# A change to a kernel

A Trainium2 kernel in Tile. Each change is traced through the code before it is run; then its result is given, and at the end why.

## The inputs

From the reference program:

~~~python
D_MODEL = 2048
BATCH = 1
SEQ = 512
DEPTH = 1
DEC_BATCH = 8
DEC_SEQ = 1
PAST_LEN = 2048
PAGE_SIZE = 128
N_META = 16
HG_WIDTH = D_MODEL // 2
AT_WIDTH = D_MODEL - HG_WIDTH
HG_DK = 128
HG_DV = 128
HG_HEADS = HG_WIDTH // HG_DV
HG_KW = HG_HEADS * HG_DK
AT_DQK = 64
AT_DV = 2 * AT_DQK
AT_HEADS = AT_WIDTH // AT_DV
AT_QKW = AT_HEADS * 2 * AT_DQK
N_BUCKETS = 32
MAX_DISTANCE = 128
MAX_EXACT = N_BUCKETS // 2
CHUNK = 64
Q_BLOCK = 128
RMS_EPS = 1e-6
NEG_INF = -1e30
PROJ_WIDTHS = [HG_KW, HG_KW, HG_WIDTH, HG_WIDTH, AT_QKW, AT_QKW, AT_WIDTH, AT_WIDTH]
D_IN = sum(PROJ_WIDTHS)
SPLIT_OFFSETS = [int(v) for v in np.cumsum(PROJ_WIDTHS)[:-1]]
kernel_name = "hymba_hgrn2_diffattn_decode_step"
_drawn_inputs = setup_inputs
def setup_inputs(seed: int = 0) -> dict:
    key = jax.random.key(seed)
    ks = jax.random.split(key, 16)
    n_pages = PAST_LEN // PAGE_SIZE
    n_phys = (5 * DEC_BATCH * n_pages + 3) // 4
    perm = jax.random.permutation(ks[5], n_phys)[:DEC_BATCH * n_pages]
    page_table = perm.reshape(DEC_BATCH, n_pages).astype(jnp.int32)
    f32 = jnp.float32
    return {
        "x_prompt": jax.random.normal(ks[0], (BATCH, SEQ, D_MODEL), f32),
        "x_sample": jax.random.normal(ks[1], (DEC_BATCH, DEC_SEQ, D_MODEL), f32),
        "cache_k": jax.random.normal(ks[2], (DEPTH, n_phys, PAGE_SIZE, AT_HEADS, 2 * AT_DQK), f32),
        "cache_v": jax.random.normal(ks[3], (DEPTH, n_phys, PAGE_SIZE, AT_HEADS, AT_DV), f32),
        "state_hgrn": 0.3 * jax.random.normal(ks[4], (DEPTH, DEC_BATCH, HG_HEADS, HG_DK, HG_DV), f32),
        "page_table": page_table,
        "meta_tokens": jax.random.normal(ks[6], (N_META, D_MODEL), f32),
        "rel_bias": 0.1 * jax.random.normal(ks[7], (N_BUCKETS, AT_HEADS), f32),
        "hgrn_lb": 0.1 * jax.random.normal(ks[8], (DEPTH + 1, HG_KW), f32),
        "norm_g": 1.0 + 0.02 * jax.random.normal(ks[9], (DEPTH, D_MODEL), f32),
        "w_in": jax.random.normal(ks[10], (DEPTH, D_MODEL, D_IN), f32) * D_MODEL ** -0.5,
        "hgrn_norm_g": 1.0 + 0.02 * jax.random.normal(ks[11], (DEPTH, HG_DV), f32),
        "diff_norm_g": 1.0 + 0.02 * jax.random.normal(ks[12], (DEPTH, AT_DV), f32),
        "diff_lambda": 0.1 * jax.random.normal(ks[13], (DEPTH, 4, AT_DQK), f32),
        "w_out": jax.random.normal(ks[14], (DEPTH, D_MODEL, D_MODEL), f32) * D_MODEL ** -0.5,
        "final_norm_g": 1.0 + 0.02 * jax.random.normal(ks[15], (D_MODEL,), f32),
    }
def setup_inputs(seed=0):
    import zlib
    import numpy as np
    out = dict(_drawn_inputs(seed))
    spreads = {}
    factors = {'rel_bias': 2.863,
     'hgrn_norm_g': 6.319,
     'diff_norm_g': 8.0,
     'diff_lambda': 8.0,
     'final_norm_g': 2.722}
    for name, (base, spread) in spreads.items():
        noise = np.random.default_rng([zlib.crc32(name.encode()), seed]).standard_normal(out[name].shape)
        drawn = base * np.exp(spread * noise) if base else spread * noise
        out[name] = __import__('jax').numpy.asarray(drawn.astype(out[name].dtype))
    for name, factor in factors.items():
        out[name] = (out[name] * factor).astype(out[name].dtype)
    return out
~~~

## The kernel

This version passes the check below. Parts that the changes do not touch are left out, as marked.

~~~python
import math
from contextlib import ExitStack
import numpy as np
import concourse.bass as bass
import concourse.tile as tile
from concourse import mybir
from concourse._compat import with_exitstack
F32 = mybir.dt.float32
F32R = mybir.dt.float32r
U32 = mybir.dt.uint32
I32 = mybir.dt.int32
AF = mybir.ActivationFunctionType
ALU = mybir.AluOpType
AX = mybir.AxisListType
P = 128
D = 2048
KC = D // P
# ... lines 18 to 27 stand in the diff
CHUNK = 64
EPS = 1e-6
NEG = -1e30
LAM_INIT = 0.8 - 0.6 * math.exp(-0.3 * 0)
W = 656
def rel_bucket(n):
    n = np.maximum(n, 0)
    nl = np.maximum(n, 16).astype(np.float32)
    large = 16 + (np.log(nl / np.float32(16)) / np.float32(math.log(128 / 16)) * np.float32(16)).astype(np.int32)
    return np.where(n < 16, n, np.minimum(large, 31))
def shape_constants():
# ... lines 39 to 49 stand in the diff
    far = np.full(P, rel_bucket(np.array(129)))
    near = rel_bucket(P - np.arange(P))
    new = np.zeros(P, np.int64)
# ... lines 53 to 60 stand in the diff
    def __init__(self, eng, clock, name):
        self.eng, self.clock, self.name = eng, clock, name
    def __getattr__(self, op):
        f = getattr(self.eng, op)
        def call(*a, **k):
            r = f(*a, **k)
            ap = a[0] if a else k["out"]
            if op == "tensor_reduce":
                ap = a[1]
            n = ap.free_size()
            if self.name == "pe":
# ... lines 72 to 77 stand in the diff
            return r
        return call
# ... lines 80 to 82 left out
def layer_kernel(ctx: ExitStack, tc: tile.TileContext, A):
    nc = tc.nc
    PSUM = bass.MemoryType.PSUM
    cp = ctx.enter_context(tc.tile_pool(name="const", bufs=1))
    big = ctx.enter_context(tc.tile_pool(name="big", bufs=1))
    wp = ctx.enter_context(tc.tile_pool(name="wp", bufs=2))
    mp = ctx.enter_context(tc.tile_pool(name="mp", bufs=1))
    sm = ctx.enter_context(tc.tile_pool(name="sm", bufs=2))
    psd = ctx.enter_context(tc.tile_pool(name="psd", bufs=3, space=PSUM))
    pst = ctx.enter_context(tc.tile_pool(name="pst", bufs=2, space=PSUM))
# ... lines 93 to 101 stand in the diff
        return pst.tile([P, 512], F32, name=name, tag="tp")
    def sc(name):
# ... lines 104 to 140 stand in the diff
    LEAD = 3
    def win(o):
# ... lines 143 to 149 stand in the diff
        blocks.append((f"ak{h}", win(AK + h), hk_))
    for h in range(H):
        blocks.append((f"av{h}", win(AV + h), hk_))
# ... lines 153 to 164 left out
    NB = len(blocks)
    raws, parts, psums = {}, {}, {}
    def load_raw(i):
        b, z = divmod(i, 2)
        if b < NB:
            raws[i] = wp.tile([P, KC // 2, P], F32, name="raw", tag="raw", bufs=3)
            load(out=raws[i], in_=blocks[b][1][z * D // 2:(z + 1) * D // 2, :].rearrange("(k p) n -> p k n", p=P))
    def split(u):
        if u >= NB * NG:
            return
        b, g = divmod(u, NG)
        i, z = divmod(u, NG // 2)
        raw = raws[i][:, z * GK:(z + 1) * GK, :]
        hi = wp.tile([P, GK, P], F32R, name="hi", tag="hi", bufs=4)
        lo = wp.tile([P, GK, P], F32R, name="lo", tag="lo", bufs=4)
        S.copy(hi, raw)
        (V if lo_on_dve(b, g) else G).tensor_tensor(lo, raw, hi.bitcast(F32), op=ALU.subtract)
        parts[u] = (hi, lo)
        if z == NG // 2 - 1:
# ... lines 184 to 239 stand in the diff
    lb = cp.tile([P, H], F32, name="lb")
    lb1 = cp.tile([P, H], F32, name="lb1")
    bm = cp.tile([P, 3, H], F32, name="bm")
    bdec = cp.tile([P, NPG, 2 * H], F32, name="bdec")
# ... lines 244 to 250 stand in the diff
        S.activation(dsum, dsum, AF.Exp)
        V.tensor_tensor(nlam, dsum[:, 1:2], dsum[:, 0:1], op=ALU.subtract)
# ... lines 253 to 259 stand in the diff
        V.tensor_tensor(lbm, lbe[:, 0, :], lbe[:, 1, :], op=ALU.add)
        V.reciprocal(lbm, lbm)
        V.tensor_tensor(lb, lbe[:, 0, :], lbm, op=ALU.mult)
        V.tensor_scalar(lb1, lb, -1.0, 1.0, op0=ALU.mult, op1=ALU.add)
        brow = hw.tile([H, W], F32, name="brow", tag="brow")
        for c0, c1 in ((0, 512), (512, W)):
# ... lines 266 to 268 left out
        load(out=rowd, in_=brow)
# ... lines 270 to 272 left out
        for i in range(3):
            T.matmul(t[:, i * H:(i + 1) * H], oh[:, OF + i * P:OF + (i + 1) * P], relb, start=True, stop=True)
        V.tensor_copy(bm.rearrange("p m h -> p (m h)"), t[:, :3 * H])
        for c in range(2):
# ... lines 277 to 282 stand in the diff
    mid = ctx.enter_context(ExitStack())
    hw = mid.enter_context(tc.tile_pool(name="hw", bufs=1))
    aq = mp.tile([P, H, CQ], F32, name="aq")
    ak = [None] * H
    hgm = [None] * H
    akS = cp.tile([P, NS, H], F32, name="akS")
    avS = cp.tile([P, NS, H], F32, name="avS")
# ... lines 290 to 298 left out
    slot = [0]
    flags = {}
# ... lines 301 to 303 left out
        flags[name] = slot[0]
    def spawn(gen, *after):
        threads.append([gen, list(after), 0])
# ... lines 307 to 318 left out
        return ran
    def fill():
# ... lines 321 to 338 stand in the diff
        while len(loaded) < min(upto, len(steps)):
            kind, s, g = steps[len(loaded)]
# ... lines 341 to 343 left out
            i = s * NPG + g
            t = pg.tile([P, H * P], F32, name="pgt", tag="pg", bufs=NPB)
# ... lines 346 to 351 stand in the diff
            return False
# ... lines 353 to 365 stand in the diff
                spawn(softmax_dec(s), "snew")
        else:
# ... lines 368 to 379 stand in the diff
        load_pages(i + 1 + AHEAD)
        return True
# ... lines 382 to 384 left out
        V.tensor_tensor(scp, scp, bdec, op=ALU.add)
# ... lines 386 to 394 left out
        t2 = tp("t_mb")
# ... lines 396 to 402 left out
        t3 = tp("t_sum")
# ... lines 404 to 407 left out
        c1 = cf.rearrange("p (h c) -> p h c", c=2)[:, :, 1]
        V.tensor_scalar(c1, c1, nlam, None, op0=ALU.mult)
# ... lines 410 to 414 left out
        ws[s] = w
# ... lines 416 to 423 left out
    def decode_q():
        for b in range(2):
            qs = hw.tile([NS, 512], F32, name="qs", tag="t3", bufs=2)
# ... lines 427 to 433 stand in the diff
        yield
    def decode_snew():
# ... lines 436 to 446 left out
    def to_tok(src, h, name, tag, dst, dst_s):
        t = tp("t_" + name)
# ... lines 449 to 468 stand in the diff
            sq = hw.tile([P, 512], F32, name="sq", tag="t6")[:, :n]
        S.activation(sq, o, AF.Square)
# ... lines 471 to 474 left out
        S.activation(sq, sq, AF.Exp, scale=-0.5)
        yield
        fill()
        V.scalar_tensor_tensor(o, o, g, sq, op0=ALU.mult, op1=ALU.mult)
    avs = {}
    def attn_head(h):
        av = avs[h]
# ... lines 482 to 505 stand in the diff
    def attn():
        live = {}
        for n in range(4 * H + 3):
            h, j = divmod(n, 4)
            if n < 4 * H and j == 0:
                if f"head{h}" not in flags or flags[f"head{h}"] >= slot[0]:
                    yield f"head{h}"
                head = heads[h]
            i3, i2, i1 = live.get(n - 3), live.get(n - 2), live.get(n - 1)
# ... lines 515 to 523 stand in the diff
                    spawn(norm_chain(aq[:, a["h"], 0:SEQ], SEQ, gat, "ra"), f"attn{a['h']}")
                del live[n - 3]
            if i2:
                a, jj = i2["head"], i2["j"]
                L2 = (jj + 1) * P
                t = tp("t_w")
# ... lines 530 to 576 stand in the diff
        return hw.tile([P, CK], F32, name=n, tag=tag, bufs=bufs)
# ... lines 578 to 612 stand in the diff
        vkm = sm.tile([NM, 2, P], F32, name="vkm", bufs=1)
        S.copy(vkm.rearrange("p a d -> p (a d)"), t[:NM, P:3 * P])
        vtok = hw.tile([P, 4, P], F32, name="hvtok", tag="t5", bufs=2)
        S.copy(vtok.rearrange("p j d -> p (j d)"), vt)
        yield
        sd = pg.tile([P, NS, P], F32, name="sd", tag="pg", bufs=NPB)
        load(out=sd, in_=A["state_hgrn"][0, :, h].rearrange("s k v -> k s v"))
        vb = pg.tile([P, NS, P], F32, name="vb", tag="pg", bufs=NPB)
# ... lines 621 to 627 stand in the diff
        S.copy(ktok.rearrange("p j d -> p (j d)"), kt)
        st = sm.tile([P, P], F32, name="st", tag="st", bufs=5)
        S.copy(st, t[:, 0:P])
        yield f"hq{h}"
# ... lines 632 to 639 stand in the diff
                am, s0, s1, jj = prev
                op = psv.tile([P, 512], F32, name="ho", tag="pv")
                T.matmul(op[:, :P], vtok[:, jj, :], am, start=True, stop=False)
                q0 = jj * P
# ... lines 644 to 652 stand in the diff
            if prev:
                S.copy(o[:, jj * P:(jj + 1) * P], op[:, :P])
            prev = None
# ... lines 656 to 662 stand in the diff
                st = sm.tile([P, P], F32, name="st", tag="st", bufs=5)
                V.scalar_tensor_tensor(st, s1, eb[:, q0 + P - 1:q0 + P], u1[:, :P], op0=ALU.mult, op1=ALU.add)
                prev = (am, s0, s1, j)
            if j == 0:
# ... lines 667 to 676 stand in the diff
                S.copy(oSh[:, h, :], t[:, 0:NS])
            yield
        flag(f"hgrn{h}")
        yield from norm_chain(o[:, 0:SEQ], SEQ, ghg, "rh")
# ... lines 681 to 687 stand in the diff
        flag(name)
        if kind == "aq":
            evac(ps, aq[:, h, :], name)
            if h == H - 1:
                spawn(decode_q(), name)
# ... lines 693 to 699 stand in the diff
        elif kind == "av":
            avs[h] = hw.tile([P, CK], F32, name="av", tag="t0", bufs=1)
# ... lines 702 to 711 left out
        elif kind == "hi":
            hvs[h] = tl("hv", "t3", 2)
            evac(ps, hvs[h], name)
# ... lines 715 to 751 stand in the diff
        for o, g, gs, k0 in ((oSh.rearrange("p h s -> p (h s)"), ghg, gSh, 0), (oSa.rearrange("p s h -> p (s h)"), gat, gSa, H)):
            sq = sm.tile([P, NS * H], F32, name="sqs", bufs=1)
# ... lines 754 to 763 stand in the diff
    QW = D // NQ
# ... lines 765 to 809 left out
    def out_end(p):
# ... lines 811 to 833 left out
        else:
            V.tensor_scalar(xsm[0], xsm[0], r[:NS, 2:3], None, op0=ALU.mult)
            V.tensor_scalar(xsm[1][:, 0:QW], xsm[1][:, 0:QW], r[:NS, 2:3], None, op0=ALU.mult)
            V.scalar_tensor_tensor(xsm[1][:, QW:], xsm[1][:, QW:], r[:NS, 2:3], gl[:NS], op0=ALU.mult, op1=ALU.mult)
# ... lines 838 to 844 stand in the diff
            while any(f"hnorm{h}" not in flags for h in range(H)):
# ... lines 846 to 878 left out
    last = {}
    for ins in list(nc.cur_bb.bb.instructions):
        e = ins.engine
        if e in last:
            tc.add_manual_dep(ins, last[e].name, mybir.DependencyInfo(mybir.DependencyClass.NoSync, mybir.DependencyReason.DATA),
                              reason="order of issue")
        last[e] = ins
# ... lines 886 to 906 left out
~~~

## The check

Each version is built for the chip and then run in the instruction-level simulator with its race detector on. The run must end, and the outputs must be finite and agree with the reference within bounds. A version can fail by a data race, a semaphore race, a deadlock, NaN or inf, wrong values, a read of memory that it has not written, or a refusal by the build. The simulator fills memory that was never written with NaN and refuses most reads of bytes that still belong to an earlier tile. Tile gives a tile its slot at its first write; tiles of one tag take their slots in the order in which the code first writes them, while other ready work may be reordered; a deadlock over slots is found when the kernel is built.

## Change 1, to the kernel above

~~~diff
--- before.py
+++ after.py
@@ -18,10 +18,11 @@
 SEQ = 512
 NS = 8
 NM = 16
+CK = NM + SEQ + NS
+CQ = SEQ + NS
 S0 = SEQ
-M0 = SEQ + NS
-CQ = SEQ + NS
-CK = SEQ + NS + NM
+K0 = NM + SEQ
+NKEY = NM + SEQ
 H = 8
 NPG = 16
 NPHYS = 160
@@ -39,11 +40,11 @@
     ident = np.eye(P, dtype=np.float32)
     t = np.arange(P)
     pair = ((t[:, None] // CHUNK == t[None, :] // CHUNK) & (t[:, None] <= t[None, :])).astype(np.float32)
-    ones = np.ones((P, P), np.float32)
     scan = np.ones((P, CK), np.float32)
-    scan[:, 0:SEQ:CHUNK] = 0.0
-    scan[:, S0:M0 + 1] = 0.0
-    cst = np.concatenate([ident, pair, ones, scan], axis=1)
+    scan[:, 0] = 0.0
+    scan[:, NM:K0:CHUNK] = 0.0
+    scan[:, K0:] = 0.0
+    cst = np.concatenate([ident, pair, scan], axis=1)
     x = np.arange(W)
     dist = 400 - np.where(x < 528, x, x - W)
     strip = np.where(dist >= 0, rel_bucket(dist), 32)
@@ -53,8 +54,6 @@
     cols = np.concatenate([strip, far, near, new])
     oh = (np.arange(33)[:, None] == cols[None, :]).astype(np.float32)
     return cst, oh
-CI, CP_, CO, CS = 0, P, 2 * P, 3 * P
-NCST = 3 * P + CK
 OF = W
 NOH = W + 3 * P
 class Counted:
@@ -72,6 +71,8 @@
                 t = 0.11 if op == "transpose" else n * (1 if ap_dtype(a[1]) == F32R else 4) / 2400 + 0.004
             elif self.name == "dve":
                 t = 0.065 + n / 960 + (0.06 if op in ("scalar_tensor_tensor", "tensor_tensor_reduce") else 0)
+            elif self.name == "act":
+                t = 0.18 + n / 1400
             else:
                 t = 0.0
             self.clock[self.name] += t
@@ -93,9 +94,13 @@
     pss = ctx.enter_context(tc.tile_pool(name="pss", bufs=2, space=PSUM))
     psv = ctx.enter_context(tc.tile_pool(name="psv", bufs=1, space=PSUM))
     dr = ctx.enter_context(tc.tile_pool(name="dr", bufs=1, space=bass.MemoryType.DRAM))
-    clock = {"pe": 0.0, "dve": 0.0}
-    V, S, G, T = Counted(nc.vector, clock, "dve"), nc.scalar, nc.gpsimd, Counted(nc.tensor, clock, "pe")
+    clock = {"pe": 0.0, "dve": 0.0, "act": 0.0}
+    V, G, T = Counted(nc.vector, clock, "dve"), nc.gpsimd, Counted(nc.tensor, clock, "pe")
     load, store = nc.sync.dma_start, nc.scalar.dma_start
+    class Act(Counted):
+        def __getattr__(self, op):
+            return getattr(self.eng, op) if op == "preload_act_table_set" else Counted.__getattr__(self, op)
+    S = Act(nc.scalar, clock, "act")
     EXPLN = "natural_log_exp_and_others"
     S.preload_act_table_set(EXPLN)
     def tp(name):
@@ -104,37 +109,29 @@
         return pss.tile([P, 512], F32, name=name, tag="sc")
     pre = ctx.enter_context(ExitStack())
     hw = pre.enter_context(tc.tile_pool(name="pre", bufs=1))
-    cst = cp.tile([P, NCST], F32, name="cst")
-    x_src = [[(0, P, A["x_prompt"][0, j * P:(j + 1) * P, :])] for j in range(4)]
-    x_src.append([(0, NS, A["x_sample"][:, 0, :]), (NS, NM, A["meta_tokens"])])
-    xn = [P, P, P, P, NS + NM]
-    xs = []
-    for j in (4, 0, 1, 2, 3):
-        t = hw.tile([P, D], F32, name=f"x{j}", tag=f"L{j}")
-        xs.append(t)
-        for (r0, n, s_) in x_src[j]:
-            load(out=t[r0:r0 + n, :], in_=s_)
+    ident = cp.tile([P, P], F32, name="ident")
+    load(out=ident, in_=A["cst"][:, 0:P])
+    xn = [P, P, P, P, NM + NS]
+    xs = [None] * 5
+    def load_x(j):
+        xs[j] = hw.tile([P, D], F32, name=f"x{j}", tag=f"L{j % 4}")
         if j == 4:
-            load(out=cst, in_=A["cst"])
-    xs = xs[1:] + xs[:1]
-    ident = cst[:, CI:CI + P]
-    pairm = cst[:, CP_:CP_ + P].bitcast(U32)
-    ones = cst[:, CO:CO + P]
-    scanm = cst[:, CS:CS + CK]
-    rows = hw.tile([34, P], F32, name="rows", tag="rows")
-    store(out=rows[0:16, :], in_=A["norm_g"][0].rearrange("(k p) -> k p", p=P))
-    store(out=rows[16:32, :], in_=A["hgrn_lb"].rearrange("r (h p) -> (r h) p", p=P))
-    store(out=rows[32:33, :], in_=A["hgrn_norm_g"])
-    store(out=rows[33:34, :], in_=A["diff_norm_g"])
-    oh = hw.tile([33, NOH], F32, name="oh", tag="oh")
-    store(out=oh, in_=A["oh"])
-    relb = hw.tile([33, H], F32, name="relb", tag="relb")
-    V.memset(relb[32:33, :], NEG)
-    store(out=relb[0:32, :], in_=A["rel_bias"])
-    dl = hw.tile([P, 256], F32, name="dl", tag="dl")
-    store(out=dl, in_=A["diff_lambda"].rearrange("a b c -> a (b c)").to_broadcast([P, 256]))
-    ptab = cp.tile([1, P], I32, name="ptab")
-    store(out=ptab, in_=A["page_table"].rearrange("(o s) p -> o (s p)", o=1))
+            load(out=xs[j][0:NM, :], in_=A["meta_tokens"])
+            load(out=xs[j][NM:NM + NS, :], in_=A["x_sample"][:, 0, :])
+        else:
+            load(out=xs[j], in_=A["x_prompt"][0, j * P:(j + 1) * P, :])
+    gB = hw.tile([P, D], F32, name="gB", tag="gB")
+    store(out=gB, in_=A["norm_g"].to_broadcast([P, D]))
+    xs4 = hw.tile([NM + NS, D], F32, name="x4", tag="L3")
+    xs[4] = xs4
+    load(out=xs4[0:NM, :], in_=A["meta_tokens"])
+    load(out=xs4[NM:NM + NS, :], in_=A["x_sample"][:, 0, :])
+    load_x(0)
+    load_x(1)
+    ones = cp.tile([P, P], F32, name="ones")
+    G.memset(ones, 1.0)
+    eps = cp.tile([P, 1], F32, name="eps")
+    G.memset(eps, EPS)
     GK = 4
     NPB = 6
     NG = KC // GK
@@ -143,7 +140,8 @@
         return A["w_in"][0, :, o * P:(o + 1) * P]
     HQ, HF, HI, HG, AQ, AK, AV, AG = (8 * i for i in range(8))
     blocks = []
-    hq_, hk_ = ((0, CQ // 2), (CQ // 2, CQ)), ((0, CK // 2), (CK // 2, CK))
+    MID = NM + SEQ // 2
+    hq_, hk_ = ((NM, MID), (MID, CK)), ((0, MID), (MID, CK))
     for h in range(H):
         blocks.append((f"aq{h}", win(AQ + h), hq_))
     for h in range(H):
@@ -184,56 +182,93 @@
             load_raw(i + 3)
     def lo_on_dve(b, g):
         return b < 2 or (b < 8 and g % 2 == 0) or (b >= NIN + KC // 2 and g % 2 == 0)
-    def group(u, mh, ml):
+    def group(u, mh, ml, only=None):
         b, g = divmod(u, NG)
         halves = blocks[b][2]
-        if g == 0:
+        if b not in psums:
             psums[b] = [psd.tile([P, c1 - c0], F32, name="ps", tag="ps") for c0, c1 in halves]
-        hi, lo = parts.pop(u)
-        for (c0, c1), ps in zip(halves, psums[b]):
+        hi, lo = parts[u] if only == 0 else parts.pop(u)
+        for z, ((c0, c1), ps) in enumerate(zip(halves, psums[b])):
+            if only not in (None, z):
+                continue
             for kk in range(GK):
                 k = g * GK + kk
-                T.matmul(ps, hi[:, kk, :], mh[k][:, c0:c1], start=k == 0, stop=False)
-                T.matmul(ps, hi[:, kk, :], ml[k][:, c0:c1], start=False, stop=False)
+                T.matmul(ps, hi[:, kk, :], mh[g][:, kk, c0:c1], start=k == 0, stop=False)
+                T.matmul(ps, hi[:, kk, :], ml[g][:, kk, c0:c1], start=False, stop=False)
             for kk in range(GK):
                 k = g * GK + kk
-                T.matmul(ps, lo[:, kk, :], mh[k][:, c0:c1], start=False, stop=k == KC - 1)
-    for i in range(3):
-        load_raw(i)
-    t = tp("t_rows")
-    T.transpose(t[:, :34], rows, ident[:34, :34])
-    cols = cp.tile([P, 34], F32, name="cols")
-    V.tensor_copy(cols, t[:, :34])
-    gx = cols[:, 0:16]
-    ghg, gat = cols[:, 32:33], cp.tile([P, 1], F32, name="gat")
-    V.tensor_scalar(gat, cols[:, 33:34], 1.0 - LAM_INIT, None, op0=ALU.mult)
-    eps = cp.tile([P, 1], F32, name="eps")
-    V.memset(eps, EPS)
-    junk = hw.tile([P, D], mybir.dt.bfloat16, name="junk", tag="junk")
-    xh = [big.tile([P, CK], F32R, name=f"xh{k}", tag=f"xh{k}") for k in range(KC)]
-    xl = [big.tile([P, CK], F32R, name=f"xl{k}", tag=f"xl{k}") for k in range(KC)]
-    for j in (4, 0, 1, 2, 3):
+                T.matmul(ps, lo[:, kk, :], mh[g][:, kk, c0:c1], start=False, stop=k == KC - 1)
+    load_raw(0)
+    xh = [big.tile([P, GK, CK], F32R, name=f"xh{g}", tag=f"xh{g}") for g in range(NG)]
+    xl = [big.tile([P, GK, CK], F32R, name=f"xl{g}", tag=f"xl{g}") for g in range(NG)]
+    junk = mp.tile([P, D], mybir.dt.bfloat16, name="junk", tag="aq")
+    turn = [0]
+    def normalise(j):
         n = xn[j]
         ss = sm.tile([P, 1], F32, name="ss", bufs=4)
         S.activation(junk[:n], xs[j][:n], AF.Square, accum_out=ss[:n])
         S.activation(ss[:n], ss[:n], AF.Ln, scale=1.0 / D, bias=eps[:n])
         S.activation(ss[:n], ss[:n], AF.Exp, scale=-0.5)
-        V.tensor_scalar(xs[j][:n], xs[j][:n], ss[:n], None, op0=ALU.mult)
+        for c0 in range(0, D, 512):
+            c1 = c0 + 512
+            V.scalar_tensor_tensor(xs[j][:n, c0:c1], xs[j][:n, c0:c1], ss[:n], gB[:n, c0:c1], op0=ALU.mult, op1=ALU.mult)
+    def to_columns(j, g):
+        turn[0] += 1
+        t = (tp if turn[0] % 2 else sc)("t_x")
+        for kk in range(GK):
+            T.transpose(t[:, kk * P:(kk + 1) * P], xs[j][:, (g * GK + kk) * P:(g * GK + kk + 1) * P], ident)
+        t3 = t.rearrange("p (k c) -> p k c", c=P)
+        cs = slice(NM + j * P, NM + (j + 1) * P)
+        S.copy(xh[g][:, :, cs], t3)
+        V.tensor_tensor(xl[g][:, :, cs], t3, xh[g][:, :, cs].bitcast(F32), op=ALU.subtract)
+    normalise(4)
     t = sc("t_xs")
     for k in range(KC):
-        T.transpose(t[:, k * 24:k * 24 + 24], xs[4][:24, k * P:(k + 1) * P], ident[:24, :24])
-    for u in range(LEAD):
+        T.transpose(t[:, k * 24:k * 24 + 24], xs4[:, k * P:(k + 1) * P], ident[:24, :24])
+    x24 = hw.tile([P, KC, 24], F32, name="x24", tag="x24")
+    V.tensor_copy(x24.rearrange("p k c -> p (k c)"), t[:, :KC * 24])
+    load_x(2)
+    load_x(3)
+    load_raw(1)
+    load_raw(2)
+    for u in range(2):
         split(u)
-    for k in range(KC):
-        ks = slice(k * P, (k + 1) * P)
-        t4 = tp("t_x")
-        for j in range(4):
-            T.transpose(t4[:, j * P:(j + 1) * P], xs[j][:, ks], ident)
-        S.activation(xh[k][:, :SEQ], t4, AF.Copy, scale=gx[:, k:k + 1])
-        V.scalar_tensor_tensor(xl[k][:, :SEQ], t4, gx[:, k:k + 1], xh[k][:, :SEQ].bitcast(F32), op0=ALU.mult, op1=ALU.subtract)
-        tk = t[:, k * 24:k * 24 + 24]
-        S.activation(xh[k][:, SEQ:CK], tk, AF.Copy, scale=gx[:, k:k + 1])
-        V.scalar_tensor_tensor(xl[k][:, SEQ:CK], tk, gx[:, k:k + 1], xh[k][:, SEQ:CK].bitcast(F32), op0=ALU.mult, op1=ALU.subtract)
+    for g in range(NG):
+        for c0, c1, s0, s1 in ((0, NM, 0, NM), (K0, CK, NM, NM + NS)):
+            xv = x24[:, g * GK:(g + 1) * GK, s0:s1]
+            G.tensor_copy(xh[g][:, :, c0:c1], xv)
+            G.tensor_tensor(xl[g][:, :, c0:c1], xv, xh[g][:, :, c0:c1].bitcast(F32), op=ALU.subtract)
+    normalise(0)
+    normalise(1)
+    for j in range(2):
+        for g in range(NG):
+            to_columns(j, g)
+    normalise(2)
+    split(2)
+    normalise(3)
+    split(3)
+    for g in range(NG):
+        group(g, xh, xl, 0)
+        to_columns(2, g)
+    for g in range(NG):
+        to_columns(3, g)
+    rows = hw.tile([18, P], F32, name="rows", tag="rows")
+    store(out=rows[0:16, :], in_=A["hgrn_lb"].rearrange("r (h p) -> (r h) p", p=P))
+    store(out=rows[16:17, :], in_=A["hgrn_norm_g"])
+    store(out=rows[17:18, :], in_=A["diff_norm_g"])
+    oh = hw.tile([33, NOH], F32, name="oh", tag="oh")
+    store(out=oh, in_=A["oh"])
+    relb = hw.tile([33, H], F32, name="relb", tag="relb")
+    V.memset(relb[32:33, :], NEG)
+    store(out=relb[0:32, :], in_=A["rel_bias"])
+    dl = hw.tile([P, 256], F32, name="dl", tag="dl")
+    store(out=dl, in_=A["diff_lambda"].rearrange("a b c -> a (b c)").to_broadcast([P, 256]))
+    ptab = cp.tile([1, P], I32, name="ptab")
+    store(out=ptab, in_=A["page_table"].rearrange("(o s) p -> o (s p)", o=1))
+    cst = cp.tile([P, P + CK], F32, name="cst")
+    store(out=cst, in_=A["cst"][:, P:])
+    pairm = cst[:, 0:P].bitcast(U32)
+    scanm = cst[:, P:P + CK]
     dp = hw.tile([P, 2, 64], F32, name="dp", tag="dp")
     dlv = dl.rearrange("p (a b c) -> p a b c", a=2, b=2)
     nlam = cp.tile([P, 1], F32, name="nlam")
@@ -244,7 +279,14 @@
     b_far, b_near, b_new = bm[:, 0, :], bm[:, 1, :], bm[:, 2, :]
     rowd = dr.tile([H, W], F32, name="rowd")
     skew = dr.tile([H, P * W], F32, name="skew")
+    gat = cp.tile([P, 1], F32, name="gat")
+    cols = cp.tile([P, 18], F32, name="cols")
+    ghg = cols[:, 16:17]
     def small_constants():
+        t = tp("t_rows")
+        T.transpose(t[:, :18], rows, ident[:18, :18])
+        V.tensor_copy(cols, t[:, :18])
+        V.tensor_scalar(gat, cols[:, 17:18], 1.0 - LAM_INIT, None, op0=ALU.mult)
         V.tensor_tensor(dp, dlv[:, :, 0, :], dlv[:, :, 1, :], op=ALU.mult)
         dsum = sm.tile([P, 2], F32, name="dsum", bufs=1)
         V.tensor_reduce(dsum, dp, axis=AX.X, op=ALU.add)
@@ -253,7 +295,7 @@
         V.tensor_scalar(nlam, nlam, -LAM_INIT, None, op0=ALU.add)
         lbm = sm.tile([P, H], F32, name="lbm", bufs=1)
         lbe = sm.tile([P, 2, H], F32, name="lbe", bufs=1)
-        lbr = cols[:, 16:32].rearrange("p (r h) -> p r h", r=2)
+        lbr = cols[:, 0:16].rearrange("p (r h) -> p r h", r=2)
         V.tensor_tensor(lbm, lbr[:, 0, :], lbr[:, 1, :], op=ALU.max)
         V.tensor_tensor(lbe, lbr, lbm.unsqueeze(1).to_broadcast([P, 2, H]), op=ALU.subtract)
         S.activation(lbe, lbe, AF.Exp)
@@ -277,6 +319,9 @@
             bv = bdec.rearrange("p g (h c) -> p g h c", c=2)[:, :, :, c]
             V.tensor_copy(bv[:, 0:NPG - 1, :], b_far.unsqueeze(1).to_broadcast([P, NPG - 1, H]))
             V.tensor_copy(bv[:, NPG - 1, :], b_near)
+    for g in range(NG):
+        group(g, xh, xl, 1)
+        split(NG + g)
     small_constants()
     pre.close()
     pg = ctx.enter_context(tc.tile_pool(name="pg", bufs=1))
@@ -321,18 +366,26 @@
         while clock["dve"] < clock["pe"] and page_step():
             pass
         clock["dve"] = max(clock["dve"], clock["pe"])
+        clock["act"] = max(clock["act"], clock["pe"] - 2.0)
+    def later(slots, **k):
+        def gen():
+            yield slots
+            store(**k)
+        spawn(gen())
     qd = dr.tile([NS, H * P], F32, name="qd")
     hvd = [dr.tile([NS, P], F32, name=f"hvd{h}") for h in range(H)]
     ck = A["cache_k"][0].rearrange("g t h d -> g t (h d)")
     cv = A["cache_v"][0].rearrange("g t h d -> g t (h d)")
     scs, qbs, ws, accs = {}, {}, {}, {}
     AHEAD = NPB - 1
-    plan = [("k", 0), ("k", 1)]
+    ACT_SLACK = 0.0
+    steps = [("k", s, g) for s in range(2) for g in range(NPG)]
     for s in range(NS):
-        plan.append(("v", s))
-        if s + 2 < NS:
-            plan.append(("k", s + 2))
-    steps = [(kind, s, g) for kind, s in plan for g in range(NPG)]
+        ks = [("k", s + 2, g) for g in range(NPG)] if s + 2 < NS else []
+        vs = [("v", s, g) for g in range(NPG)]
+        steps += ks[:2]
+        for i in range(NPG):
+            steps += vs[i:i + 1] + ks[i + 2:i + 3]
     loaded = []
     done = [0]
     def load_pages(upto):
@@ -346,6 +399,18 @@
             r = nc.sync.value_load(ptab[0:1, i:i + 1], min_val=0, max_val=NPHYS - 1)
             load(out=t, in_=(ck if kind == "k" else cv)[bass.ds(r, 1), :, :].rearrange("o t c -> (o t) c"))
             loaded.append(t)
+    scaled = set()
+    def scale_page(i):
+        kind, s, g = steps[i]
+        vt = loaded[i].rearrange("p (h d) -> p h d", d=P)
+        for h in range(H):
+            S.activation(vt[:, h, :], vt[:, h, :], AF.Copy, scale=ws[s][:, g, h:h + 1])
+        scaled.add(i)
+    def prepare(i):
+        while i < len(steps) and steps[i][0] == "k":
+            i += 1
+        if i < len(loaded) and i not in scaled and f"w{steps[i][1]}" in flags and clock["act"] < clock["pe"] + ACT_SLACK:
+            scale_page(i)
     def page_step():
         i = done[0]
         if i >= len(steps):
@@ -353,13 +418,14 @@
         kind, s, g = steps[i]
         if kind == "k" and flags.get("q", slot[0]) >= slot[0]:
             return False
-        if kind == "v" and f"w{s}" not in flags:
+        if kind == "v" and (f"w{s}" not in flags or g == 0 and s and flags.get(f"pv{s - 1}", slot[0]) >= slot[0]):
             return False
         load_pages(i + 1)
         pt = loaded[i]
         if kind == "k":
             if g == 0:
                 scs[s] = sm.tile([P, NPG + 1, 2 * H], F32, name="scd", bufs=2)
+            prepare(i + 1)
             V.tensor_tensor(pt, pt, qbs[s], op=ALU.mult)
             V.tensor_reduce(scs[s][:, g, :], pt.rearrange("p (a d) -> p a d", d=64), axis=AX.X, op=ALU.add)
             if g == NPG - 1:
@@ -368,12 +434,18 @@
             if g == 0:
                 accs[s] = pg.tile([P, H, P], F32, name="acc", tag="acc")
             acc, w = accs[s], ws[s]
+            prepare(i + 1)
             vt = pt.rearrange("p (h d) -> p h d", d=P)
-            for h in range(H):
-                if g == 0:
-                    V.tensor_scalar(acc[:, h, :], vt[:, h, :], w[:, g, h:h + 1], None, op0=ALU.mult)
-                else:
-                    V.scalar_tensor_tensor(acc[:, h, :], vt[:, h, :], w[:, g, h:h + 1], acc[:, h, :], op0=ALU.mult, op1=ALU.add)
+            if g and i in scaled:
+                V.tensor_tensor(acc, acc, vt, op=ALU.add)
+            elif i in scaled:
+                V.tensor_copy(acc, vt)
+            else:
+                for h in range(H):
+                    if g == 0:
+                        V.tensor_scalar(acc[:, h, :], vt[:, h, :], w[:, g, h:h + 1], None, op0=ALU.mult)
+                    else:
+                        V.scalar_tensor_tensor(acc[:, h, :], vt[:, h, :], w[:, g, h:h + 1], acc[:, h, :], op0=ALU.mult, op1=ALU.add)
             if g == NPG - 1:
                 spawn(pv_end(s))
         done[0] += 1
@@ -427,7 +499,7 @@
             t = tp("t_q")
             for h in range(4):
                 T.transpose(t[:NS, h * P:(h + 1) * P], aq[:, b * 4 + h, S0:S0 + NS], ident)
-            V.tensor_scalar(qs, t[:NS, :], -1.0, None, op0=ALU.mult)
+            S.activation(qs, t[:NS, :], AF.Copy, scale=-1.0)
             store(out=qd[:, b * 512:(b + 1) * 512], in_=qs)
         load_pages(AHEAD)
         flag("q")
@@ -449,20 +521,16 @@
         for j in range(4):
             T.transpose(t[:, j * P:(j + 1) * P], src[:, j * P:(j + 1) * P], ident)
         t2 = tp("t2_" + name)
-        T.transpose(t2[:NS + NM, 0:P], src[:, S0:CK], ident)
-        T.transpose(t2[:NM, P:2 * P], src[:, M0:CK], ident)
-        tok = hw.tile([P, 4, P], F32, name=name, tag=tag, bufs=2)
-        S.copy(tok.rearrange("p j d -> p (j d)"), t)
-        st = sm.tile([NS + NM, P], F32, name="stk", bufs=1)
-        S.copy(st, t2[:NS + NM, 0:P])
-        vm = sm.tile([NM, P], F32, name="vm", bufs=2)
-        S.copy(vm, t2[:NM, P:2 * P])
-        store(out=dst[0, 0, NM:, h, :].rearrange("(j p) d -> p j d", p=P), in_=tok)
-        store(out=dst[0, 0, 0:NM, h, :], in_=st[NS:NS + NM])
-        store(out=dst_s[0, :, 0, h, :], in_=st[0:NS])
-        return tok, vm
+        T.transpose(t2[:NM + NS, 0:P], src[:, SEQ:CK], ident)
+        tok = hw.tile([P, 5, P], F32, name=name, tag=tag, bufs=2)
+        S.copy(tok[:, 0:4, :].rearrange("p j d -> p (j d)"), t)
+        S.copy(tok[:NM + NS, 4, :], t2[:NM + NS, 0:P])
+        store(out=dst[0, 0, 0:SEQ, h, :].rearrange("(j p) d -> p j d", p=P), in_=tok[:, 0:4, :])
+        store(out=dst[0, 0, SEQ:NKEY, h, :], in_=tok[0:NM, 4, :])
+        store(out=dst_s[0, :, 0, h, :], in_=tok[NM:NM + NS, 4, :])
+        return tok
     def k_out(h):
-        to_tok(ak[h], h, "ktok", "t4", A["k_prompt"], A["k_sample"])
+        to_tok(ak[h], h, "ktok", "t5", A["k_prompt"], A["k_sample"])
         yield
     def norm_chain(o, n, g, name, sq=None):
         if sq is None:
@@ -482,24 +550,10 @@
         strip = hw.tile([P, 528], F32, name="strip", tag="t1", bufs=2)
         flat = skew[h]
         load(out=strip, in_=bass.AP(tensor=flat.tensor, offset=flat.offset, ap=[[W - 1, P], [1, 528]]))
-        vtok, vm = to_tok(av, h, "vtok", "t5", A["v_prompt"], A["v_sample"])
-        V.tensor_copy(avS[:, :, h], av[:, S0:S0 + NS])
-        yield
-        pms = []
-        for c in range(2):
-            cs = slice(c * 64, (c + 1) * 64)
-            pm = sc("pm")
-            for i in range(4):
-                T.matmul(pm[:, (3 - i) * NM:(4 - i) * NM], aq[cs, h, i * P:(i + 1) * P], ak[h][cs, M0:CK], start=True, stop=True)
-            pms.append(pm)
-        smt = sm.tile([P, 2, 4, NM], F32, name="smt")
-        for c in range(2):
-            V.tensor_tensor(smt[:, c], pms[c][:, :4 * NM].rearrange("p (j m) -> p j m", j=4),
-                            strip[:, 0:512].rearrange("p (j x) -> p j x", x=P)[:, :, 0:NM], op=ALU.add)
-        mm = sm.tile([P, 2, 4], F32, name="mm")
-        V.tensor_reduce(mm, smt, axis=AX.X, op=ALU.min)
-        heads[h] = dict(h=h, strip=strip, vtok=vtok, vm=vm, smt=smt, mm=mm, nm=sm.tile([P, 2, 4], F32, name="nm"),
-                        s1=sm.tile([P, 2, 4], F32, name="s1"), s2=sm.tile([P, 2, 4], F32, name="s2"))
+        vtok = to_tok(av, h, "vtok", "t5", A["v_prompt"], A["v_sample"])
+        G.tensor_copy(avS[:, :, h], av[:, K0:CK])
+        heads[h] = dict(h=h, strip=strip, vtok=vtok, nm=sm.tile([P, 3, 4], F32, name="nm"),
+                        s1=sm.tile([P, 4, 2], F32, name="s1"))
         flag(f"head{h}")
         yield
     heads = {}
@@ -515,9 +569,9 @@
             if i3:
                 a, jj = i3["head"], i3["j"]
                 o = i3["o"]
-                T.matmul(o[:, :P], a["vm"], i3["wmT"], start=True, stop=False)
                 for i in range(jj + 1):
-                    T.matmul(o[:, :P], a["vtok"][:, i, :], i3["wT"][:, i * P:(i + 1) * P], start=False, stop=i == jj)
+                    T.matmul(o[:, :P], a["vtok"][:, i, :], i3["wT"][:, i * P:(i + 1) * P], start=i == 0, stop=False)
+                T.matmul(o[:, :P], a["vtok"][0:NM, jj + 1, :], i3["wmT"], start=False, stop=True)
                 S.copy(aq[:, a["h"], jj * P:(jj + 1) * P], o[:, :P])
                 if jj == 3:
                     flag(f"attn{a['h']}")
@@ -530,47 +584,51 @@
                 for i in range(jj + 1):
                     T.transpose(t[:, i * P:(i + 1) * P], i2["p"][0][:, i * P:(i + 1) * P], ident)
                 i2["o"] = psv.tile([P, 512], F32, name="o", tag="pv")
-                T.transpose(i2["o"][:NM, P:2 * P], i2["wm"], ident)
+                T.transpose(i2["o"][:NM, P:2 * P], i2["p"][0][:, L2:L2 + NM], ident)
                 i2["wT"] = hw.tile([P, 512], F32, name="wT", tag="t4", bufs=2)
                 S.copy(i2["wT"][:, :L2], t[:, :L2])
                 i2["wmT"] = sm.tile([NM, P], F32, name="wmT")
                 S.copy(i2["wmT"], i2["o"][:NM, P:2 * P])
             if n < 4 * H:
-                L = (j + 1) * P
-                it = dict(head=head, j=j, p=[], sc=[])
+                L = (j + 1) * P + NM
+                it = dict(head=head, j=j, p=[], sc=[], se=[])
                 live[n] = it
                 for c in range(2):
                     cs = slice(c * 64, (c + 1) * 64)
                     s_ = sc("sc")
-                    T.matmul(s_[:, :L], aq[cs, h, j * P:(j + 1) * P], ak[h][cs, 0:L], start=True, stop=True)
+                    T.matmul(s_[:, :min(L, 512)], aq[cs, h, j * P:(j + 1) * P], ak[h][cs, 0:min(L, 512)], start=True, stop=True)
                     it["sc"].append(s_)
+                    if L > 512:
+                        e_ = tp("se")
+                        T.matmul(e_[:, :NM], aq[cs, h, j * P:(j + 1) * P], ak[h][cs, 512:L], start=True, stop=True)
+                        it["se"].append(e_)
             fill()
             if i1:
                 a, jj = i1["head"], i1["j"]
-                L1 = (jj + 1) * P
+                L1 = (jj + 1) * P + NM
+                p0, p1 = i1["p"]
                 r = sm.tile([P, 2], F32, name="r")
-                V.tensor_tensor(r, a["s1"][:, :, jj], a["s2"][:, :, jj], op=ALU.add)
-                V.reciprocal(r, r)
+                V.reciprocal(r, a["s1"][:, jj, :])
                 V.tensor_scalar(r[:, 1:2], r[:, 1:2], nlam, None, op0=ALU.mult)
-                p0, p1 = i1["p"]
-                V.tensor_scalar(p1[:, :L1], p1[:, :L1], r[:, 1:2], None, op0=ALU.mult)
-                V.scalar_tensor_tensor(p0[:, :L1], p0[:, :L1], r[:, 0:1], p1[:, :L1], op0=ALU.mult, op1=ALU.add)
-                pm_ = a["smt"][:, :, 3 - jj, :]
-                wm = i1["wm"] = sm.tile([P, NM], F32, name="wm")
-                V.tensor_scalar(wm, pm_[:, 1, :], r[:, 1:2], None, op0=ALU.mult)
-                V.scalar_tensor_tensor(wm, pm_[:, 0, :], r[:, 0:1], wm, op0=ALU.mult, op1=ALU.add)
+                S.activation(p1[:, :L1], p1[:, :L1], AF.Copy, scale=r[:, 1:2])
             if n < 4 * H:
                 a = head
+                x0 = 384 - j * P
                 for c in range(2):
-                    p = hw.tile([P, 512], F32, name=f"p{c}", tag=f"t{2 + c}", bufs=2)
+                    p = hw.tile([P, NKEY], F32, name=f"p{c}", tag=f"t{2 + c}", bufs=2)
                     it["p"].append(p)
-                    V.tensor_tensor_reduce(p[:, :L], it["sc"][c][:, :L], a["strip"][:, 400 - j * P:528], 1.0, a["mm"][:, c, 3 - j:4 - j],
+                    m = 3.0e38
+                    if L > 512:
+                        m = a["nm"][:, 2, c:c + 1]
+                        V.tensor_tensor_reduce(p[:, 512:L], it["se"][c][:, :NM], a["strip"][:, x0 + 512:x0 + L], 1.0, 3.0e38,
+                                               op0=ALU.add, op1=ALU.min, accum_out=m)
+                    V.tensor_tensor_reduce(p[:, :min(L, 512)], it["sc"][c][:, :min(L, 512)], a["strip"][:, x0:x0 + min(L, 512)], 1.0, m,
                                            op0=ALU.add, op1=ALU.min, accum_out=a["nm"][:, c, j:j + 1])
                 for c in range(2):
                     p, nm = it["p"][c], a["nm"][:, c, j:j + 1]
-                    S.activation(p[:, :L], p[:, :L], AF.Exp, bias=nm, scale=-1.0, accum_out=a["s1"][:, c, j:j + 1])
-                    pm_ = a["smt"][:, c, 3 - j, :]
-                    S.activation(pm_, pm_, AF.Exp, bias=nm, scale=-1.0, accum_out=a["s2"][:, c, j:j + 1])
+                    S.activation(p[:, :L], p[:, :L], AF.Exp, bias=nm, scale=-1.0, accum_out=a["s1"][:, j, c:c + 1])
+            if i1:
+                V.scalar_tensor_tensor(p0[:, :L1], p0[:, :L1], r[:, 0:1], p1[:, :L1], op0=ALU.mult, op1=ALU.add)
             yield
     fts, hvs, qes, ebs = {}, {}, {}, {}
     def tl(n, tag, bufs):
@@ -578,35 +636,33 @@
     def hgrn(h):
         f = fts[h]
         kx, b = tl("hk", "t1", 2), tl("hb", "t1", 2)
-        V.tensor_scalar(f, f, lb1[:, h:h + 1], lb[:, h:h + 1], op0=ALU.mult, op1=ALU.add)
-        V.tensor_scalar(kx, f, -1.0, 1.0, op0=ALU.mult, op1=ALU.add)
+        S.activation(f, f, AF.Identity, scale=lb1[:, h:h + 1], bias=lb[:, h:h + 1])
+        S.activation(kx, f, AF.Identity, scale=-1.0, bias=1.0)
         S.activation(f, f, AF.Ln)
         yield f"hgrn{h - 1}" if h else None
         V.tensor_tensor_scan(b, scanm, f, 0.0, op0=ALU.mult, op1=ALU.add)
         ke, kd, eb = f, tl("kd", "t2", 2), tl("eb", "t2", 2)
         ebs[h] = eb
         S.activation(eb, b, AF.Exp)
-        S.activation(ke, b, AF.Exp, scale=-1.0)
-        bl = b[:, CHUNK - 1:SEQ:CHUNK]
-        V.tensor_tensor(kd[:, :SEQ].rearrange("p (c t) -> p c t", t=CHUNK), bl.unsqueeze(2).to_broadcast([P, 8, CHUNK]),
-                        b[:, :SEQ].rearrange("p (c t) -> p c t", t=CHUNK), op=ALU.subtract)
-        V.tensor_tensor(kd[:, M0:CK], b[:, CK - 1:CK].to_broadcast([P, NM]), b[:, M0:CK], op=ALU.subtract)
-        yield
-        S.activation(kd[:, :SEQ], kd[:, :SEQ], AF.Exp)
-        S.activation(kd[:, M0:CK], kd[:, M0:CK], AF.Exp)
-        V.tensor_tensor(ke[:, :SEQ], ke[:, :SEQ], kx[:, :SEQ], op=ALU.mult)
-        yield
-        V.tensor_tensor(kd[:, :SEQ], kd[:, :SEQ], kx[:, :SEQ], op=ALU.mult)
-        V.tensor_tensor(kd[:, M0:CK], kd[:, M0:CK], kx[:, M0:CK], op=ALU.mult)
+        S.activation(ke[:, 0:K0], b[:, 0:K0], AF.Exp, scale=-1.0)
+        bl = b[:, NM + CHUNK - 1:K0:CHUNK]
+        G.tensor_tensor(kd[:, NM:K0].rearrange("p (c t) -> p c t", t=CHUNK), bl.unsqueeze(2).to_broadcast([P, 8, CHUNK]),
+                        b[:, NM:K0].rearrange("p (c t) -> p c t", t=CHUNK), op=ALU.subtract)
+        G.tensor_tensor(kd[:, 0:NM], b[:, NM - 1:NM].to_broadcast([P, NM]), b[:, 0:NM], op=ALU.subtract)
+        yield
+        S.activation(kd[:, 0:K0], kd[:, 0:K0], AF.Exp)
+        G.tensor_tensor(ke[:, NM:K0], ke[:, NM:K0], kx[:, NM:K0], op=ALU.mult)
+        yield
+        G.tensor_tensor(kd[:, 0:K0], kd[:, 0:K0], kx[:, 0:K0], op=ALU.mult)
         yield f"hi{h}"
         v = hvs[h]
         t = sc("t_hv")
-        T.transpose(t[:NS, 0:P], v[:, S0:S0 + NS], ident)
-        T.transpose(t[:NM, P:2 * P], v[:, M0:CK], ident)
-        T.transpose(t[:NM, 2 * P:3 * P], kd[:, M0:CK], ident)
+        T.transpose(t[:NS, 0:P], v[:, K0:CK], ident)
+        T.transpose(t[:NM, P:2 * P], v[:, 0:NM], ident)
+        T.transpose(t[:NM, 2 * P:3 * P], kd[:, 0:NM], ident)
         vt = tp("t_hvt")
         for j in range(4):
-            T.transpose(vt[:, j * P:(j + 1) * P], v[:, j * P:(j + 1) * P], ident)
+            T.transpose(vt[:, j * P:(j + 1) * P], v[:, NM + j * P:NM + (j + 1) * P], ident)
         hv8 = sm.tile([NS, P], F32, name="hv8", bufs=1)
         S.copy(hv8, t[:NS, 0:P])
         store(out=hvd[h], in_=hv8)
@@ -621,7 +677,7 @@
         load(out=vb, in_=hvd[h].rearrange("(o s) d -> o s d", o=1).to_broadcast([P, NS, P]))
         kt = tp("t_hkt")
         for j in range(4):
-            T.transpose(kt[:, j * P:(j + 1) * P], kd[:, j * P:(j + 1) * P], ident)
+            T.transpose(kt[:, j * P:(j + 1) * P], kd[:, NM + j * P:NM + (j + 1) * P], ident)
         t = sc("t_s0")
         T.matmul(t[:, 0:P], vkm[:, 1, :], vkm[:, 0, :], start=True, stop=True)
         ktok = hw.tile([P, 4, P], F32, name="hktok", tag="t4", bufs=2)
@@ -632,8 +688,8 @@
         qe = qes[h]
         o = mp.tile([P, CQ], F32, name="hgm", tag=f"ak{h}")
         hgm[h] = o
-        eS = eb[:, S0:S0 + NS].unsqueeze(2).to_broadcast([P, NS, P])
-        kS = kx[:, S0:S0 + NS].unsqueeze(2).to_broadcast([P, NS, P])
+        eS = eb[:, K0:CK].unsqueeze(2).to_broadcast([P, NS, P])
+        kS = kx[:, K0:CK].unsqueeze(2).to_broadcast([P, NS, P])
         prev = None
         for j in range(5):
             if prev:
@@ -644,9 +700,9 @@
                 T.matmul(op[:, 0:CHUNK], s0, qe[:, q0:q0 + CHUNK], start=False, stop=False)
                 T.matmul(op[:, CHUNK:P], s1, qe[:, q0 + CHUNK:q0 + P], start=False, stop=True)
             if j < 4:
-                cs = slice(j * P, (j + 1) * P)
+                ks, cs = slice(NM + j * P, NM + (j + 1) * P), slice(j * P, (j + 1) * P)
                 ap, u0, u1 = sc("at"), sc("up"), tp("up")
-                T.matmul(ap[:, :P], ke[:, cs], qe[:, cs], start=True, stop=True)
+                T.matmul(ap[:, :P], ke[:, ks], qe[:, cs], start=True, stop=True)
                 T.matmul(u0[:, :P], ktok[0:CHUNK, j, :], vtok[0:CHUNK, j, :], start=True, stop=True)
                 T.matmul(u1[:, :P], ktok[CHUNK:P, j, :], vtok[CHUNK:P, j, :], start=True, stop=True)
             fill()
@@ -656,7 +712,7 @@
             if j < 4:
                 am = amask[j % 2]
                 V.copy_predicated(am, pairm, ap[:, :P])
-                q0 = j * P
+                q0 = NM + j * P
                 s0 = st
                 s1 = sm.tile([P, P], F32, name="st", tag="st", bufs=5)
                 V.scalar_tensor_tensor(s1, s0, eb[:, q0 + CHUNK - 1:q0 + CHUNK], u0[:, :P], op0=ALU.mult, op1=ALU.add)
@@ -667,10 +723,10 @@
                 G.tensor_tensor(vb, vb, kS, op=ALU.mult)
                 G.tensor_tensor(sd, sd, eS, op=ALU.mult)
             if j == 2:
-                V.tensor_tensor(sd, sd, vb, op=ALU.add)
+                G.tensor_tensor(sd, sd, vb, op=ALU.add)
             if j == 4:
-                store(out=A["s_prompt"][0, 0, h], in_=st)
-                store(out=A["s_sample"][0, :, h].rearrange("s k v -> k s v"), in_=sd)
+                later(2, out=A["s_prompt"][0, 0, h], in_=st)
+                later(2, out=A["s_sample"][0, :, h].rearrange("s k v -> k s v"), in_=sd)
                 t = tp("t_os")
                 for s in range(NS):
                     T.matmul(t[:, s:s + 1], sd[:, s, :], qe[:, S0 + s:S0 + s + 1], start=True, stop=True)
@@ -681,7 +737,8 @@
         flag(f"hnorm{h}")
     def evac(ps, dst, name):
         for (c0, c1), p in zip(blocks[bidx[name]][2], ps):
-            S.activation(dst[:, c0:c1], p, AF.Copy, scale=-0.125 if name[:2] == "aq" else 1.0)
+            o_ = 0 if dst.free_size() == CK else NM
+            S.activation(dst[:, c0 - o_:c1 - o_], p, AF.Copy, scale=-0.125 if name[:2] == "aq" else 1.0)
     bidx = {b[0]: i for i, b in enumerate(blocks)}
     def block_done(name, ps):
         kind, h = name[:2], int(name[2:]) if name[0] != "o" else 0
@@ -693,7 +750,7 @@
         elif kind == "ak":
             ak[h] = mp.tile([P, CK], F32, name=f"ak{h}", tag=f"ak{h}")
             evac(ps, ak[h], name)
-            V.tensor_copy(akS[:, :, h], ak[h][:, S0:S0 + NS])
+            G.tensor_copy(akS[:, :, h], ak[h][:, K0:CK])
             spawn(k_out(h), name)
             if h == H - 1:
                 spawn(decode_snew(), name)
@@ -715,37 +772,39 @@
         elif kind == "hq":
             qe = qes[h] = hw.tile([P, CQ], F32, name="qe", tag="t3", bufs=2)
             eb = ebs[h]
-            half = CQ // 2
-            V.tensor_tensor(qe[:, 0:half], ps[0], eb[:, 0:half], op=ALU.mult)
-            V.tensor_tensor(qe[:, half:SEQ], ps[1][:, 0:SEQ - half], eb[:, half:SEQ], op=ALU.mult)
-            V.tensor_copy(qe[:, S0:CQ], ps[1][:, SEQ - half:half])
+            half = SEQ // 2
+            V.tensor_tensor(qe[:, 0:half], ps[0], eb[:, NM:MID], op=ALU.mult)
+            V.tensor_tensor(qe[:, half:SEQ], ps[1][:, 0:half], eb[:, MID:K0], op=ALU.mult)
+            V.tensor_copy(qe[:, S0:CQ], ps[1][:, half:half + NS])
         elif kind in ("hg", "ag"):
             g = hw.tile([P, CQ], F32, name="gate", tag="t3", bufs=2)
             for (c0, c1), p in zip(hq_, ps):
-                S.activation(g[:, c0:c1], p, AF.Silu)
+                S.activation(g[:, c0 - NM:c1 - NM], p, AF.Silu)
             mix, gs = (hgm[h], gSh) if kind == "hg" else (aq[:, h, :], gSa)
             if name == blocks[NIN - 1][0]:
-                for _ in gate(g, mix, gs[:, h, :]):
+                for _ in gate(g, mix, gs[:, h, :], True):
                     pass
                 flag("gates")
             else:
                 spawn(gate(g, mix, gs[:, h, :]), name)
         else:
             out_block(int(name[1]), int(name[2:]), ps[0])
-    def gate(g, mix, gs):
-        fill()
-        V.tensor_tensor(mix[:, 0:SEQ], mix[:, 0:SEQ], g[:, 0:SEQ], op=ALU.mult)
-        V.tensor_copy(gs, g[:, S0:CQ])
-        yield
-    mh, ml = [None] * KC, [None] * KC
+    def gate(g, mix, gs, last=False):
+        e = V if last else G
+        e.tensor_tensor(mix[:, 0:SEQ], mix[:, 0:SEQ], g[:, 0:SEQ], op=ALU.mult)
+        e.tensor_copy(gs, g[:, S0:CQ])
+        yield
+    mh, ml = [None] * NG, [None] * NG
     def mixed(k):
         return hgm[k] if k < H else aq[:, k - H, :]
     def mix_split(k, c0, c1):
-        if mh[k] is None:
-            mh[k] = big.tile([P, CQ], F32R, name=f"mh{k}", tag=f"xh{k}")
-            ml[k] = big.tile([P, CQ], F32R, name=f"ml{k}", tag=f"xl{k}")
-        S.copy(mh[k][:, c0:c1], mixed(k)[:, c0:c1])
-        V.tensor_tensor(ml[k][:, c0:c1], mixed(k)[:, c0:c1], mh[k][:, c0:c1].bitcast(F32), op=ALU.subtract)
+        g, kk = divmod(k, GK)
+        if mh[g] is None:
+            mh[g] = big.tile([P, GK, CQ], F32R, name=f"mh{g}", tag=f"xh{g}")
+            ml[g] = big.tile([P, GK, CQ], F32R, name=f"ml{g}", tag=f"xl{g}")
+        hi, lo = mh[g][:, kk, c0:c1], ml[g][:, kk, c0:c1]
+        S.copy(hi, mixed(k)[:, c0:c1])
+        V.tensor_tensor(lo, mixed(k)[:, c0:c1], hi.bitcast(F32), op=ALU.subtract)
     def decode_end():
         V.tensor_tensor(wnew, wnew, avS, op=ALU.mult)
         V.tensor_tensor(oSa, oSa, wnew, op=ALU.add)
@@ -754,10 +813,11 @@
             yield from norm_chain(o, NS * H, g, "rs", sq)
             ov = oSh if k0 == 0 else oSa.rearrange("p s h -> p h s")
             V.tensor_tensor(gs, gs, ov, op=ALU.mult)
-            for h in range(H):
-                k = k0 + h
-                V.tensor_copy(mh[k][:, S0:CQ], gs[:, h, :])
-                V.tensor_tensor(ml[k][:, S0:CQ], gs[:, h, :], mh[k][:, S0:CQ].bitcast(F32), op=ALU.subtract)
+            for g in range(2):
+                gg = k0 // GK + g
+                gv = gs[:, g * GK:(g + 1) * GK, :]
+                V.tensor_copy(mh[gg][:, :, S0:CQ], gv)
+                V.tensor_tensor(ml[gg][:, :, S0:CQ], gv, mh[gg][:, :, S0:CQ].bitcast(F32), op=ALU.subtract)
             yield
         flag("samp")
     NQ = 4
@@ -838,7 +898,8 @@
             for i in range(2):
                 store(out=A["y_sample"][:, 0, i * 1024:(i + 1) * 1024], in_=xsm[i])
     todo = []
-    for u in range(NB * NG):
+    block_done(blocks[0][0], psums.pop(0))
+    for u in range(NG, NB * NG):
         slot[0] += 1
         b, g = divmod(u, NG)
         if b == NIN and g == 0:
~~~

### Trace

**Step 1. Hunks in order.**
- Constants: keys become meta 0:16, prompt 16:528, sample 528:536. `K0=NKEY=528`, `CK=536`, `CQ=520`, and `M0` goes.
- `shape_constants`: new scan zeros; ones leave `cst`.
- `Counted` and `Act`: ScalarE gets a clock.
- Loading: `ident`, `gB`, `x4` (tag `L3`), `ones` and `eps`.
- `MID=272`, with new halves.
- `group`: gains `only`; operands become `mh[g][:, kk]`.
- Prologue: `normalise`, `to_columns`, `x24`, `junk` in tag `aq`, block 0 done by halves.
- Small constants: read 18 rows.
- Decode: `later`, interleaved `steps`, `scale_page`, `prepare`, a `pv` gate.
- `to_tok`: five-chunk tile in `t5`.
- Attention: meta joined to the scores, `se` in tag `tp`, `nm` and `s1` reshaped.
- HGRN: shifted offsets, work moved to G and S.
- `evac`, `qe`, gates, `mix_split`, `decode_end`: new layout.
- Main loop: starts at `NG`.

**Step 2. Prologue coverage.** Does `group(g, xh, xl, 0)` read unwritten columns? Block 0 uses `hq_ = ((16,272),(272,536))`. `to_columns(0, g)` writes 16:144 and `to_columns(1, g)` writes 144:272, which covers half 0. j=2 and j=3 write 272:528, and the `x24` loop writes 0:16 and 528:536. Half 1 is complete before `group(g, xh, xl, 1)`. `parts[u] if only == 0 else parts.pop(u)` keeps the weights between the two passes. Each half has its own PSUM tile and one `start` at k=0. Coverage holds.

**Step 3. Tag `L3`.** `load_x(3)` needs the slot of `xs4`. The readers of `xs4` are `normalise(4)` and the 16 transposes, all written before `load_x(3)`. They wait for loads ahead of it on the sync queue and for `gB` on the other queue, so no cycle forms. `junk` leaves tag `aq` after `normalise(3)`, before the first `evac` into `aq`.

**Step 4. Splits.** The old prologue split `range(LEAD)`, i.e. 0,1,2; the new one reaches unit 7 before u=4. A main-loop call with offset `LEAD` would split 7 again; that call is left out. A second split would reread `raws[3]` on ScalarE while the load for raw 6 waits for that slot. The printed ScalarE work in between is the small constants and `evac`, and neither waits for a later sync load. The printed lines show no fault.

**Step 5. Attention offsets.** Strip value at (p, x) has distance 400-x+p. With `x0 = 384 - j*P` and key c, distance is 16+jP+p-c, correct because query jP+p stands at key 16+jP+p. For j=0, L=144 reads x 384:528. For j=3, L=528: columns 0:512 in `sc`, 512:528 in `se`, strip 0:528. `m` is written by the `se` reduction before the second one takes it. Each operation has one PSUM input and one SBUF input. `vtok[0:NM, jj+1, :]` holds keys from (jj+1)*128, matching `p[:, L2:L2+NM]`; chunk 4 exists for jj=3.
`se` takes both `tp` slots at j=3 and `fill()` runs before its readers. Page steps take no PSUM tile, so the slots free normally.

**Step 6. HGRN.** The scan resets at 0, at 16, 80, … 464, and over 528:536. `kd` is written and read on 0:528 only. `qe` takes `eb[:,16:272]`, then `eb[:,272:528]`; `ps[1][:,256:264]` is the sample. State decay for j=0 reads `eb` at 79 and 143, and for j=3 at 463 and 527: right chunk ends. GpSimd receives SBUF operands only. `AF.Identity` with `bias=1.0` goes through an immediate, and identity is in every table set.

**Step 7. Decode order.** The new list is
`steps = [("k", s, g) for s in range(2) ...]`, then for s=0 `steps += ks[:2]`, then v(0,0), k(2,2), v(0,1), … . Steps 0..31 are k(0,·) and k(1,·). Steps 32 and 33 are k(2,0) and k(2,1), and step 34 is v(0,0). Formerly step 32 was v(0,0), stopped by `f"w{s}" not in flags`.

Does anything hold k(2,0) until sample 0's scores are consumed? The k gate is only `flags.get("q", slot[0]) >= slot[0]`. At g=0 the step runs `scs[s] = sm.tile([P, NPG + 1, 2 * H], F32, name="scd", bufs=2)`. `scs[0]` and `scs[1]` fill both slots, and k(2,0)'s `V.tensor_reduce(scs[2][:, 0, :], ...)` is the third tile's first write. It must wait for the last accessor of `scs[0]`, inside `softmax_dec(0)`, which has `V.tensor_tensor(scp, scp, bdec, ...)`. That thread was started by `spawn(softmax_dec(s), "snew")` and waits for `snew`.

**Step 8. Is step 32 written before `snew`?** `q` comes just after `aq7`, so k steps can start near slot 34. `decode_snew` is spawned only by `ak7`, after u=63. A k page counts 2·(0.065+1024/960) ≈ 2.26 µs on `clock["dve"]`. An `ak` unit counts 12·(272+264)/2400 + 24·0.004 ≈ 2.78 µs on `clock["pe"]`. Thirty such slots give 83 µs, and `k_out` transposes add about 0.66 µs per head, near 88 µs in all. Other counted V work in these blocks is small: `lo_on_dve` is false for b from 8 to 15, and the `akS` copy moved to G. `while clock["dve"] < clock["pe"] and page_step()` therefore allows about 38 steps, more than 33. The slot-by-slot call of `fill` is in left-out lines; the norm, attention and HGRN threads show its form.

So k(2,0) is written while `softmax_dec(0)` has emitted nothing. The closing loop adds `tc.add_manual_dep(ins, last[e].name, ...)` for every engine, so VectorE's order is the written order. The reduce into `scs[2]` waits for a slot freed only by a VectorE instruction that must come after it: a cycle.

**Step 9. Remaining decode places.** `prepare` scales a page only if loaded and `w{s}` is flagged, and `scaled` selects add or copy, so no weight is applied twice. The `pv` gate orders `acc` reuse. `later` delays stores; its `st` tag has five slots. `decode_end` writes columns 512:520 of `mh[gg]` for groups 0,1 then 2,3, matching `k0 // GK + g`. The rebound `g` there is not needed after `norm_chain` has returned. These places close.

**Step 10. Weighing.** Layout, masks and prologue coverage agree with the lines. The fault that stands is the ungated k(2,0), k(2,1) ahead of v(0,0) against two `scd` slots, with VectorE issue order fixed. It does not depend on run-time timing, since the trace order comes from the counted clocks. The remaining doubt is the unseen placement of `fill` in the main loop. The forecast is a deadlock over slots, found at build.

Verdict before the run: it deadlocks (chance of passing: 20 in 100).

### Result

The version deadlocked.

~~~text
DeadlockException: Deadlock detected!
Tile scd_2752 (needed by I-2754, InstTensorReduce from kernel.py::65) is waiting for a slot of tag 'scd' (without tag= or offset=, a tile's tag is its name) of pool 'sm' (bufs=2); all of that tag's slots are held by scd_1520, scd_2136.
Tile pgt_2798 (needed by I-2808, InstDMACopy from kernel.py::400) is waiting for a slot of tag 'pg' of pool 'pg' (bufs=6); all of that tag's slots are held by pgt_2584, pgt_2597, pgt_2642, pgt_2700, pgt_2741, pgt_2755.
If the tiles on a line above must be live at the same time, raise bufs= for their tag or give some of them another tag.
  line 964, in kernel: with tile.TileContext(nc) as tc:
~~~

## Why change 1 failed

Another version passed the same check. Against the failing version:

~~~diff
--- before.py
+++ after.py
@@ -416,7 +416,7 @@
         if i >= len(steps):
             return False
         kind, s, g = steps[i]
-        if kind == "k" and flags.get("q", slot[0]) >= slot[0]:
+        if kind == "k" and (flags.get("q", slot[0]) >= slot[0] or g == 0 and s > 1 and f"w{s - 2}" not in flags):
             return False
         if kind == "v" and (f"w{s}" not in flags or g == 0 and s and flags.get(f"pv{s - 1}", slot[0]) >= slot[0]):
             return False
@@ -602,7 +602,6 @@
                         e_ = tp("se")
                         T.matmul(e_[:, :NM], aq[cs, h, j * P:(j + 1) * P], ak[h][cs, 512:L], start=True, stop=True)
                         it["se"].append(e_)
-            fill()
             if i1:
                 a, jj = i1["head"], i1["j"]
                 L1 = (jj + 1) * P + NM
@@ -611,6 +610,9 @@
                 V.reciprocal(r, a["s1"][:, jj, :])
                 V.tensor_scalar(r[:, 1:2], r[:, 1:2], nlam, None, op0=ALU.mult)
                 S.activation(p1[:, :L1], p1[:, :L1], AF.Copy, scale=r[:, 1:2])
+            fill()
+            if i1:
+                V.scalar_tensor_tensor(p0[:, :L1], p0[:, :L1], r[:, 0:1], p1[:, :L1], op0=ALU.mult, op1=ALU.add)
             if n < 4 * H:
                 a = head
                 x0 = 384 - j * P
@@ -627,8 +629,6 @@
                 for c in range(2):
                     p, nm = it["p"][c], a["nm"][:, c, j:j + 1]
                     S.activation(p[:, :L], p[:, :L], AF.Exp, bias=nm, scale=-1.0, accum_out=a["s1"][:, j, c:c + 1])
-            if i1:
-                V.scalar_tensor_tensor(p0[:, :L1], p0[:, :L1], r[:, 0:1], p1[:, :L1], op0=ALU.mult, op1=ALU.add)
             yield
     fts, hvs, qes, ebs = {}, {}, {}, {}
     def tl(n, tag, bufs):
~~~

The new `steps` list emits `steps += ks[:2]` before the first value page. Indices 0 to 31 are the key pages of samples 0 and 1, index 32 is k(2,0), and v(0,0) is only index 34. At g == 0, k(2,0) creates a third `scd` tile with `bufs=2`. In the failing version the only test for a key step is the `"q"` flag.

The message shows this: `scd_2752`, needed by the `InstTensorReduce` I-2754, waits while `scd_1520` and `scd_2136` hold both slots. The softmax of sample 0, which reads the first tile, starts only after `"snew"`, so it is written later. `tc.add_manual_dep` chains each engine's instructions in written order, so the VectorE reduce waits for a slot that later VectorE work must free. The `pg` line is likely a consequence: pages loaded ahead cannot leave their six slots.

The earlier plan put v(0,0) at index 32, where `f"w{s}" not in flags` stopped it and every later key step.

In hunk 1 the repair adds `g == 0 and s > 1 and f"w{s - 2}" not in flags`, which delays the third tile until the weights of s - 2 exist. This cures the order rather than silencing the check. The deciding rule, that tiles of one tag wait for a slot, comes from the message; the engine chain comes from the code.

On a chip. The build stops while the instructions are being ordered, so no program exists and nothing reaches a chip.

The trace in hindsight. Steps 7 and 8 decided it: k(2,0) at index 32, two `scd` slots, and fixed VectorE order. One number in step 8 is false: "`k_out` transposes add about 0.66 µs per head". `to_tok` now makes 5 transposes at 0.11, so 0.55 µs. The total falls to about 87 µs, still about 38 page steps against the 33 needed.

"near slot 34" and the number of `fill` calls were guesses over left-out lines, as was the rest of `softmax_dec`. The result agrees with the count that enough steps ran before `"snew"`. The doubt about splitting unit 7 twice in step 4 is settled as harmless: the message names no `hi`, `lo` or `raw` tile, and the repair leaves the splits as they are and passes. No second fault was named.

To carry over. When a list of work steps is interleaved anew, find which gate used to stop the step that opens a new tile. Then check, with the written order fixed on each engine, that the last accessor of the tile before it in that slot, reader or writer, does not stand behind the new tile's first write, on the same engine or through what that accessor waits for.
